# A change to a kernel

A Trainium2 kernel in Tile. Each change is traced through the code before it is run; then its result is given, and at the end why.

## The inputs

From the reference program:

~~~python
D_MODEL = 1024
BATCH = 1
SEQ = 512
DEPTH = 2
HEAD_DIM = 64
SB_HEADS = 8
SB_WIDTH = SB_HEADS * HEAD_DIM
CONV_CH = 512
CONV_WIDTH = 3
ATT_HEADS = 16
KV_HEADS = 4
GQA_REP = ATT_HEADS // KV_HEADS
ATT_WIDTH = ATT_HEADS * HEAD_DIM
KV_WIDTH = KV_HEADS * HEAD_DIM
IDX_HEADS = 8
IDX_DIM = 64
TOPK_MAX = 256
REL_BUCKETS = 32
REL_MAX_DIST = 128
FFN_HIDDEN = ((-(-8 * D_MODEL // 3) + 255) // 256) * 256
QBLOCK = 128
EPS = 1e-6
N_EVEN = (DEPTH + 1) // 2
N_ODD = DEPTH // 2
EVEN_IN = 3 * SB_WIDTH + 3 * CONV_CH
ODD_IN = ATT_WIDTH + 2 * KV_WIDTH + IDX_HEADS * IDX_DIM + IDX_DIM + IDX_HEADS
kernel_name = "hybrid_stickbreak_shortconv_dsa_block"
_drawn_inputs = setup_inputs
def setup_inputs(seed: int = 0) -> dict:
    key = jax.random.key(seed)
    ks = jax.random.split(key, 14)
    f32 = jnp.float32
    nrm = lambda k, shape, fan_in: jax.random.normal(k, shape, f32) * fan_in ** -0.5
    return {
        'x': jax.random.normal(ks[0], (BATCH, SEQ, D_MODEL), f32),
        'norm_mix': 1.0 + 0.01 * jax.random.normal(ks[1], (DEPTH, D_MODEL), f32),
        'norm_ffn': 1.0 + 0.01 * jax.random.normal(ks[2], (DEPTH, D_MODEL), f32),
        'ev_w_in': nrm(ks[3], (N_EVEN, D_MODEL, EVEN_IN), D_MODEL),
        'ev_conv_w': nrm(ks[4], (N_EVEN, CONV_WIDTH, CONV_CH), CONV_WIDTH),
        'ev_w_out': nrm(ks[5], (N_EVEN, SB_WIDTH + CONV_CH, D_MODEL), SB_WIDTH + CONV_CH),
        'od_w_in': nrm(ks[6], (N_ODD, D_MODEL, ODD_IN), D_MODEL),
        'od_q_gain': 1.0 + 0.01 * jax.random.normal(ks[7], (N_ODD, HEAD_DIM), f32),
        'od_k_gain': 1.0 + 0.01 * jax.random.normal(ks[8], (N_ODD, HEAD_DIM), f32),
        'od_w_out': nrm(ks[9], (N_ODD, ATT_WIDTH, D_MODEL), ATT_WIDTH),
        'rel_bias': 0.5 * jax.random.normal(ks[10], (REL_BUCKETS, ATT_HEADS), f32),
        'ffn_w_gate': nrm(ks[11], (DEPTH, D_MODEL, FFN_HIDDEN), D_MODEL),
        'ffn_w_up': nrm(ks[12], (DEPTH, D_MODEL, FFN_HIDDEN), D_MODEL),
        'ffn_w_down': nrm(ks[13], (DEPTH, FFN_HIDDEN, D_MODEL), FFN_HIDDEN),
    }
def setup_inputs(seed=0):
    import zlib
    import numpy as np
    out = dict(_drawn_inputs(seed))
    spreads = {}
    factors = {'norm_mix': 3.191,
     'norm_ffn': 12.887,
     'od_q_gain': 48.44,
     'od_k_gain': 54.881,
     'rel_bias': 8.0}
    for name, (base, spread) in spreads.items():
        noise = np.random.default_rng([zlib.crc32(name.encode()), seed]).standard_normal(out[name].shape)
        drawn = base * np.exp(spread * noise) if base else spread * noise
        out[name] = __import__('jax').numpy.asarray(drawn.astype(out[name].dtype))
    for name, factor in factors.items():
        out[name] = (out[name] * factor).astype(out[name].dtype)
    return out
~~~

## The kernel

This version passes the check below. Parts that the changes do not touch are left out, as marked.

~~~python
import math
from contextlib import ExitStack
import numpy as np
import concourse.bass as bass
from concourse import mybir
F32 = mybir.dt.float32
F32R = mybir.dt.float32r
ALU = mybir.AluOpType
AF = mybir.ActivationFunctionType
PSUM = bass.MemoryType.PSUM
DRAM = bass.MemoryType.DRAM
P = 128
S = 512
D = 1024
KC = D // P
TB = S // P
HID = 2816
HC = HID // P
WARM = 24
ORDER = None
RATE0, LAG0 = 0.8, 5
LAGR_FFN, LAGR_MIX = 5, 7
L1_ORDER = {mybir.EngineType.PE, mybir.EngineType.DVE, mybir.EngineType.Activation,
            mybir.EngineType.Pool}
LAG_W, LAG_KI, LAG_DOT, LAG_CH, LAG_TK, LAG_TQ, LAG_T1, LAG_N, LAG_C, LAG_LO, LAG_P, EXPS = 3, 8, 5, 4, 8, 6, 4, 8, 11, 2, 3, 1
LAG_Z = 14
LAG_K, T1P, B2, LAG_KLO, P1 = 2, 3, 'adbc', 2, 0
EARLY, SQ_ACT = 3, 0
DOT_PACE = 1
DBL_ACT, K_POOL = True, False
PACE = (4.8, 5.0, 5.3)
NORM_POOL, NORM_ACT = (1,), (3,)
Q_POOL = ((1,), (2, 3))
EPS = 1e-6
NEG = -1e30
FILL = -3e38
TAKEN = -3.4e38
ARENA_KB = 104.5
EARLY = 2
T1P = 4
LAG_K = 3
NORM_POOL = (0, 1)
NORM_ACT = (3,)
LAG_CH = 4
LAG_TQ = 5
Q_POOL = ((2,), (2, 3))
B2 = 'dbca'
LAG_N = 8
LAG_TK = 8
LAGR_FFN = 6
LAG_KLO = 1
LAG_Z = 14
LAG_W = 4
LAG_C = 11
LAG_DOT = 5
K_POOL = False
def rel_buckets():
    d = np.arange(S)
    exact = 16
    df = np.maximum(d, 1).astype(np.float32)
    large = exact + (np.log(df / np.float32(exact)).astype(np.float32)
                     / np.float32(math.log(128 / exact)) * np.float32(16)).astype(np.int32)
    b = np.where(d < exact, d, np.minimum(large, 31))
    oh = np.zeros((32, S), np.float32)
    oh[b, d] = 1.0
    return oh
class Net:
    def __init__(self, tc, I, onehot, out):
        self.tc, self.nc, self.I, self.oh, self.out = tc, tc.nc, I, onehot, out
    def R(self, off_kb, *dims):
        n = 1
        for d in dims:
            n *= d
        o = int(off_kb * 256)
        r, f = self.arena[:, o:o + n], self.arena.bitcast(F32)[:, o:o + n]
        if len(dims) == 2:
            r = r.rearrange("p (a b) -> p a b", a=dims[0])
            f = f.rearrange("p (a b) -> p a b", a=dims[0])
        elif len(dims) == 3:
            r = r.rearrange("p (a b c) -> p a b c", a=dims[0], b=dims[1])
            f = f.rearrange("p (a b c) -> p a b c", a=dims[0], b=dims[1])
        elif len(dims) == 4:
            r = r.rearrange("p (a b c d) -> p a b c d", a=dims[0], b=dims[1], c=dims[2])
            f = f.rearrange("p (a b c d) -> p a b c d", a=dims[0], b=dims[1], c=dims[2])
        return r, f
    def mm3(self, ps, wh, wl, xh, xl, first, last):
        mm = self.nc.tensor.matmul
        mm(ps, wh, xh, start=first, stop=False)
        mm(ps, wh, xl, start=False, stop=False)
        mm(ps, wl, xh, start=False, stop=last)
    def weights(self, src, kk, n, lo=None):
        if self.split_ahead:
            want, w = self.split_ahead.pop(0)
            assert want == (kk, n)
            self.after(LAG_W, self.split_next)
            return w
        return self.new_weights(src, kk, n, lo)
    def plan(self, tiles):
        self.todo, self.split_ahead = list(tiles), []
        for _ in range(2):
            self.split_next()
    def split_next(self):
        if self.todo:
            t = self.todo.pop(0)
            self.split_ahead.append((t[1:3], self.new_weights(*t)))
    def fm_tiles(self, W, col0, ncols, kc, gcols, per, pair, lo):
        tiles = []
        for b0 in range(0, ncols, gcols * pair):
            for k0 in range(0, kc, per):
                kk = min(per, kc - k0)
                for g0 in range(b0, min(b0 + gcols * pair, ncols), gcols):
                    gc = min(gcols, ncols - g0)
                    tiles.append((W[k0 * P:(k0 + kk) * P, col0 + g0:col0 + g0 + gc].rearrange(
                        "(k p) n -> p k n", p=P), kk, gc, lo))
        return tiles
    def tm_tiles(self, W, col0, kc, lo):
        return [(W[k0 * P:(k0 + 2) * P, col0:col0 + 512].rearrange("(k p) n -> p k n", p=P),
                 2, 512, lo) for k0 in range(0, kc, 2)]
    def new_weights(self, src, kk, n, lo):
        nc = self.nc
        raw = self.wraw.tile([P, kk, n], F32, name="raw", tag="raw")
        nc.sync.dma_start(raw, src)
        wh = self.wsp.tile([P, kk, n], F32R, name="wh", tag="wh")
        wl = self.wsp.tile([P, kk, n], F32R, name="wl", tag="wl")
        nc.scalar.copy(wh, raw)
        (lo or nc.vector).tensor_tensor(wl, raw, wh.bitcast(F32), op=ALU.subtract)
        return wh, wl
    def acc(self, name="acc"):
        self.turn = (self.turn + 1) % len(self.banks)
        return self.bank(self.banks[self.turn], name)
    def bank(self, tag, name):
        return self.pp.tile([P, S], F32, name=name, tag=tag, bufs=2 if tag == "z" else 1)
    def few_banks(self, few):
        self.banks = few or B2
        self.turn = -1
    def split(self, h, src, g=None, eng=None):
        nc = self.nc
        hr, hf, lr = h
        if g is None:
            nc.scalar.copy(hr, src)
            nc.vector.tensor_tensor(lr, src, hf, op=ALU.subtract)
        else:
            nc.scalar.activation(hr, src, AF.Copy, scale=g)
            nc.vector.scalar_tensor_tensor(lr, src, g, hf, op0=ALU.mult, op1=ALU.subtract)
    def proj_fm(self, W, col0, ncols, xs, evac, n0=0, lo=None, gcols=256, per=4, pair=1):
        N = S - n0
        kc = len(xs)
        for b0 in range(0, ncols, gcols * pair):
# ... lines 149 to 151 left out
            for k0 in range(0, kc, per):
                kk = min(per, kc - k0)
                for (g0, gc), pg in zip(groups, ps):
# ... lines 155 to 157 left out
                    for m in range(-(-gc // P)):
# ... lines 159 to 162 left out
                        for k in range(kk):
                            h, l = xs[k0 + k]
                            self.mm3(out, wh[:, k, c], wl[:, k, c], h[:, n0:], l[:, n0:],
                                     k0 + k == 0, k0 + k == kc - 1)
                            if k0 + k == kc - 1:
                                evac(g0 // P + m, out)
                            self.slot()
    def proj_tm(self, W, col0, xs, evac, lo=None):
        ps = [self.acc() for _ in range(TB)]
        kc = len(xs)
        mm = self.nc.tensor.matmul
        for k0 in range(0, kc, 2):
            wh, wl = self.weights(
                W[k0 * P:(k0 + 2) * P, col0:col0 + 512].rearrange("(k p) n -> p k n", p=P),
                2, 512, lo)
            for tb in range(TB):
                t = slice(tb * P, (tb + 1) * P)
                for k in range(2):
                    c = k0 + k
                    h, l = xs[c]
                    mm(ps[tb], h[:, t], wh[:, k], start=c == 0, stop=False)
                    mm(ps[tb], h[:, t], wl[:, k], start=False, stop=False)
                    mm(ps[tb], l[:, t], wh[:, k], start=False, stop=c == kc - 1)
                    if c == kc - 1:
                        evac(tb, ps[tb])
                    self.slot()
    def slot(self):
        self.slots += 1
        due = sorted((e for e in self.events if e[0] <= self.slots), key=lambda e: e[:2])
        self.events = [e for e in self.events if e[0] > self.slots]
        for e in due:
            e[2]()
        for st in self.streams:
            st[2] = min(st[2] + st[1], 2.0)
            while st[2] >= 1 and self.step(st):
                st[2] -= 1
    def step(self, st):
        if not st[3]:
            return next(st[0], False)
        with self.tc.high_priority(offset=st[3]):
            return next(st[0], False)
    def after(self, n, fn, key=0):
        self.events.append((self.slots + n, key, fn))
    def stream(self, gen, rate, ahead=0):
        st = [gen, rate, 0.0, ahead]
        self.streams.append(st)
        return st
    def drain(self, st, until=None):
        while st[0].gi_frame is not None and not (until and until()):
            self.slot()
    def stats_add(self, c):
        nc = self.nc
        if c == 0:
            nc.gpsimd.tensor_tensor(self.ssq, self.xT[:, c], self.xT[:, c], op=ALU.mult)
            return
        sq = self.cst.tile([P, S], F32, name="sqx", tag="sqx")
        if c < KC - 1:
            nc.gpsimd.tensor_tensor(sq, self.xT[:, c], self.xT[:, c], op=ALU.mult)
            nc.gpsimd.tensor_tensor(self.ssq, self.ssq, sq, op=ALU.add)
        else:
            nc.scalar.activation(sq, self.xT[:, c], AF.Square)
            nc.vector.tensor_tensor(self.ssq, self.ssq, sq, op=ALU.add)
    def newton(self, y, v, t, src=None):
        nc = self.nc
        nc.vector.tensor_tensor(t, y, y, op=ALU.mult)
        nc.vector.scalar_tensor_tensor(t, t, -0.5, v, op0=ALU.mult, op1=ALU.mult)
        nc.vector.scalar_tensor_tensor(y, t, 1.5, y, op0=ALU.add, op1=ALU.mult)
    def rstd_mm(self):
        nc = self.nc
        ps = self.bank("z", "pstat")
        nc.tensor.matmul(ps, self.ones, self.ssq, start=True, stop=True)
        v = self.cst.tile([P, S], F32, name="sqx", tag="sqx")
        nc.vector.tensor_scalar(v, ps, 1.0 / D, EPS, op0=ALU.mult, op1=ALU.add)
        nc.scalar.activation(self.rbc, v, AF.Abs_reciprocal_sqrt)
        self.newton(self.rbc, v, self.ssq)
        self.after(8, self.rstd_cols)
    def rstd_cols(self):
        nc = self.nc
        pc = self.bank("z", "pstat")
        for tb in range(TB):
            nc.tensor.matmul(pc[:, tb:tb + 1], self.rbc[0:1, tb * P:(tb + 1) * P],
                             self.ones[0:1, 0:1], start=True, stop=True)
        nc.vector.tensor_copy(self.rcol, pc[:, 0:TB])
    def setup(self):
        nc, I = self.nc, self.I
        cst = self.cst
        self.ones = cst.tile([P, P], F32, name="ones")
        nc.vector.memset(self.ones, 1.0)
        self.zero = cst.tile([P, 1], F32, name="zero")
        nc.vector.memset(self.zero, 0.0)
        self.ssq = cst.tile([P, S], F32, name="ssq")
# ... lines 254 to 256 left out
        self.eye = cst.tile([P, P], F32R, name="eye")
        nc.vector.tensor_copy(self.eye, one)
        self.ident = self.eye.bitcast(F32)
        self.xT = cst.tile([P, KC, S], F32, name="xT")
        self.rbc = cst.tile([P, S], F32, name="rbc")
        self.rcol = cst.tile([P, TB], F32, name="rcol")
        self.rq = cst.tile([P, 2 * TB], F32, name="rq")
        self.arena = cst.tile([P, int(ARENA_KB * 256)], F32R, name="arena")
        rows, self.rows2 = self.ssq[0:16, 0:P], self.ssq[0:32, P:2 * P]
        self.cols = cst.tile([P, 48], F32, name="cols")
# ... lines 267 to 273 left out
    def setup_rest(self):
        nc, I = self.nc, self.I
        rows = self.rows2
        nc.scalar.dma_start(rows[0:16, :], I["norm_ffn"].rearrange("l (c p) -> (l c) p", p=P))
        nc.scalar.dma_start(rows[16:28, :], I["ev_conv_w"][0].rearrange("w (c p) -> (w c) p", p=P))
        for j in range(2):
            nc.scalar.dma_start(rows[28:29, j * 64:(j + 1) * 64], I["od_q_gain"])
            nc.scalar.dma_start(rows[29:30, j * 64:(j + 1) * 64], I["od_k_gain"])
        ps = self.bank("z", "pstat")
        nc.tensor.transpose(ps[:, 0:30], rows[0:30, :], self.ident[0:30, 0:30])
        nc.vector.tensor_copy(self.cols[:, 16:46], ps[:, 0:30])
        nc.vector.tensor_scalar(self.cols[:, 46:47], self.cols[:, 44:45], 0.125, None, op0=ALU.mult)
    def g_mix(self, layer, c):
        return self.cols[:, layer * 8 + c:layer * 8 + c + 1]
    def g_ffn(self, layer, c):
        return self.cols[:, 16 + layer * 8 + c:16 + layer * 8 + c + 1]
    def bias_table(self):
        nc, I = self.nc, self.I
        with self.tc.tile_pool(name="bt", bufs=1) as bp:
            rb = bp.tile([32, 16], F32, name="rb")
            nc.scalar.dma_start(rb, I["rel_bias"])
            oh = bp.tile([32, S], F32, name="oh")
# ... lines 296 to 298 left out
            ft = bp.tile([16, 640], F32, name="ft")
            nc.vector.memset(ft, NEG)
            nc.vector.tensor_copy(ft[:, 127:639], ps[0:16, :])
            self.F = self.dram.tile([16, 640], F32, name="F")
            nc.scalar.dma_start(self.F, ft)
    def load_x(self, xp):
        nc = self.nc
        xr = self.I["x"].rearrange("o (b p) d -> p (o b) d", p=P)
        xt = xp.tile([P, TB, D], F32, name="x_tm")
# ... lines 308 to 318 left out
    def first_rstd(self, xp):
        nc = self.nc
        xt = self.x_tm
        ss = xp.tile([P, TB], F32, name="ss")
        junk = xp.tile([P, D], F32, name="junk")
# ... lines 324 to 327 left out
        t = xp.tile([P, TB], F32, name="t4")
# ... lines 329 to 333 left out
        dg = xp.tile([P, S], F32, name="dg")
# ... lines 335 to 341 left out
    def stack(self, dsts, ps, eng=None, lag=0):
        nc = self.nc
        rows = [(slice(64 * e, 64 * e + 64), slice(64 - 64 * e, 128 - 64 * e)) for e in range(2)]
        for (r, f), (own, oth) in zip(dsts, rows):
            nc.scalar.copy(r[own], ps[own])
        def low():
            for (r, f), (own, oth) in zip(dsts, rows):
                (eng or nc.vector).tensor_tensor(r[oth], ps[own], f[own], op=ALU.subtract)
        if lag:
            self.after(lag, low, -1)
        else:
            low()
    def qk(self, z, qs, kd, kl, e, stop=True):
        own = slice(64 * e, 64 * e + 64)
        self.nc.tensor.matmul(z, qs, kd, start=True, stop=False)
        self.nc.tensor.matmul(z, qs[own], kl[own], start=False, stop=stop)
    def stick(self, heads, keys, sp, state):
        nc = self.nc
        outs = {}
        def first(h, qb, ws):
# ... lines 362 to 367 left out
            om = sp.tile([P, nk + 1], F32, name="om", tag=f"om{qb}", bufs=1)
            be = sp.tile([P, nk], F32, name="be", tag=f"be{qb}", bufs=2)
# ... lines 370 to 381 left out
        def second(h, ws):
# ... lines 383 to 385 left out
            def turn(kbs, j):
                self.turns += 1
                pt = self.bank("tb"[self.turns % 2] if state["acc"] else "t", "pt")
                wh = sp.tile([P, S], F32R, name="wth", tag="wth", bufs=4)
                wl = sp.tile([P, S], F32R, name="wtl", tag="wtl", bufs=4)
# ... lines 391 to 399 left out
            def prod(kbs, wh, wl, place):
                for kb in kbs:
                    a = slice(place[kb], place[kb] + (TB - kb) * P)
                    v = self.vs[:, kb, h]
                    nc.tensor.matmul(po[:, kb * P:], v, wh[:, a], start=kb == 0, stop=False)
                    nc.tensor.matmul(po[:, kb * P:], v, wl[:, a], start=False, stop=kb == 2)
# ... lines 406 to 418 left out
            if e == 0:
                outs[i] = sp.tile([P, S], F32, name="o", tag="o")
            tmp = sp.tile([P, S], F32, name="ptmp", tag="ptmp")
# ... lines 422 to 444 left out
    def layer0_mix(self):
        nc, I = self.nc, self.I
        W = I["ev_w_in"][0]
        xs = self.xs
        vs, vsf = self.R(88, TB, 8, 2 * 64)
        self.vs = vs
        vv = vs.rearrange("p t h (a d) -> p t h a d", a=2)
        vvf = vsf.rearrange("p t h (a d) -> p t h a d", a=2)
        heads = []
        with self.tc.tile_pool(name="xin", bufs=1) as xp:
# ... lines 455 to 457 left out
            for k0 in range(0, KC, 2):
# ... lines 459 to 461 left out
                for m in range(4):
                    c = slice(m * P, (m + 1) * P)
                    for k in range(2):
                        h, l = xs[k0 + k]
                        self.mm3(ps[m], wh[:, k, c], wl[:, k, c], h, l, k0 + k == 0,
                                 k0 + k == KC - 1)
            self.first_rstd(xp)
            for m in range(4):
                qs = self.R(32 + 4 * m, 2, S)
                self.stack([(qs[0][:, e], qs[1][:, e]) for e in range(2)], ps[m])
                heads.append(qs[0])
        self.setup_rest()
        self.bias_table()
        with self.tc.tile_pool(name="l0", bufs=1) as sp:
            def ev_v(tb, ps):
                v = ps.rearrange("p (h d) -> p h d", d=64)
                self.split((vv[:, tb, :, 0], vvf[:, tb, :, 0], vv[:, tb, :, 1]), v,
                           g=self.rcol[:, tb:tb + 1])
            def k_proj(i):
                b = 64 + 6 * i
                (kd, kdf), kl = self.R(b, 2, S), self.R(b + 4, S)[0]
                def ev_k(m, ps):
                    kt = sp.tile([P, S], F32, name="kt", tag="ct0")
                    nc.vector.tensor_tensor(kt, ps, self.rbc, op=ALU.mult)
                    for e in range(2):
                        own, oth = slice(64 * e, 64 * e + 64), slice(64 - 64 * e, 128 - 64 * e)
                        nc.scalar.copy(kd[own, e], kt[own])
                        nc.gpsimd.tensor_copy(kd[oth, e], kt[own])
                        nc.vector.tensor_tensor(kl[own], kt[own], kdf[own, e], op=ALU.subtract)
                self.proj_fm(W, 512 + i * P, P, xs, ev_k, gcols=P, per=8)
                return kd, kl
            conv = []
            state = {"k": 0, "v": False, "acc": False}
            keys = []
            def conv_chunk(j):
                t = sp.tile([P, S], F32, name="ct", tag="ct0")
                g = sp.tile([P, S + 2], F32, name="cg", tag="cg")
                y = sp.tile([P, S], F32, name="cy", tag="cy")
                ah, ahf = self.R(48 + 4 * j, S)
                al = self.R(50 + 4 * j, S)[0]
                def ev_c(m, ps):
                    nc.vector.tensor_tensor(t, ps, self.rbc, op=ALU.mult)
                    nc.vector.tensor_tensor(t, t, self.rbc, op=ALU.mult)
                    nc.gpsimd.memset(g[:, 0:2], 0.0)
                def ev_u(m, ps):
                    nc.vector.tensor_tensor(g[:, 2:], ps, t, op=ALU.mult)
                    w = [self.cols[:, 32 + 4 * tap + j:33 + 4 * tap + j] for tap in range(3)]
                    nc.scalar.activation(y, g[:, 0:S], AF.Copy, scale=w[0])
                    nc.vector.scalar_tensor_tensor(y, g[:, 1:S + 1], w[1], y, op0=ALU.mult,
                                                   op1=ALU.add)
                    nc.vector.scalar_tensor_tensor(y, g[:, 2:S + 2], w[2], y, op0=ALU.mult,
                                                   op1=ALU.add)
                    nc.vector.tensor_tensor(y, y, self.rbc, op=ALU.mult)
                def ev_b(m, ps):
                    nc.vector.tensor_tensor(y, ps, y, op=ALU.mult)
                    self.split((ah, ahf, al), y)
                for col, ev in ((2048, ev_c), (2560, ev_u), (1536, ev_b)):
                    self.proj_fm(W, col + j * P, P, xs, ev, gcols=P, per=8)
                conv.append((ah, al))
            def more_keys():
                state["k"] += 1
            st = self.stream(self.stick(heads, keys, sp, state), RATE0)
            for i in range(4):
                keys.append(k_proj(i))
                self.after(LAG0, more_keys)
                if i == 0:
                    self.proj_tm(W, 1024, xs, ev_v)
                    self.after(LAG0, lambda: state.update(v=True))
                    self.few_banks("ad")
                    state["acc"] = True
# ... lines 532 to 537 left out
            self.residual_proj(I["ev_w_out"][0], att + conv, self.xh3,
                               lambda c: self.g_ffn(0, c), pair=2)
    def residual_proj(self, W, ins, out3, gain, scale_r=False, tmp=None, pair=1, part=False,
                      lo=None):
        nc = self.nc
        def ev(m, ps):
            if scale_r:
                t = tmp.tile([P, S], F32, name="rt", tag="ft")
                nc.vector.tensor_tensor(t, ps, self.rbc, op=ALU.mult)
                nc.vector.tensor_tensor(self.xT[:, m], self.xT[:, m], t, op=ALU.add)
            else:
                nc.vector.tensor_tensor(self.xT[:, m], self.xT[:, m], ps, op=ALU.add)
            if not part:
                self.split(out3(m), self.xT[:, m], g=gain(m))
                self.stats_add(m)
        self.proj_fm(W, 0, D, ins, ev, pair=pair, lo=lo)
        if not part:
            self.after(LAGR_MIX if scale_r else LAGR_FFN, self.rstd_mm)
    def ffn(self, layer, xs, g0):
        nc, I = self.nc, self.I
        Wg, Wu, Wd = I["ffn_w_gate"][layer], I["ffn_w_up"][layer], I["ffn_w_down"][layer]
        last = layer == 1
        with self.tc.tile_pool(name=f"ffn{layer}", bufs=2) as fp:
            extra = fp.tile([P, 8 * S], F32R, name="extra", bufs=1)
# ... lines 562 to 565 left out
            for c0 in range(0, HC, 2):
                sil = [None, None]
                def ev_g(m, ps):
                    t = fp.tile([P, S], F32, name="ft", tag="ft")
                    nc.vector.tensor_tensor(t, ps, self.rbc, op=ALU.mult)
                    s = fp.tile([P, S], F32, name="fs", tag="fs")
                    nc.scalar.activation(s, t, AF.Silu)
                    sil[m] = s
                def ev_u(m, ps):
                    p = fp.tile([P, S], F32, name="fp", tag="fp")
                    nc.vector.tensor_tensor(p, ps, sil[m], op=ALU.mult)
                    (h, hf), l = hid[c0 + m]
                    self.split((h, hf, l), p)
                self.proj_fm(Wg, c0 * P, 256, xs, ev_g)
                self.proj_fm(Wu, c0 * P, 256, xs, ev_u)
                if last and c0 < 2 * KC:
                    ps = self.bank("z", "pstat")
                    for tb in range(TB):
                        t = slice(tb * P, (tb + 1) * P)
                        nc.tensor.transpose(ps[:, t], self.xT[:, c0 // 2, t], self.ident)
                    nc.vector.tensor_copy(self.xT[:, c0 // 2], ps)
            if not last:
                self.plan(self.fm_tiles(Wd, 0, D, HC, 256, 4, 1, None) + self.l1_tiles())
                self.residual_proj(Wd, gs, self.xh3, lambda c: self.g_mix(1, c), scale_r=True,
                                   tmp=fp)
                return
            for half in range(2):
                def ev_d(tb, ps):
                    o = fp.tile([P, S], F32, name="fo", tag="fo")
                    nc.vector.scalar_tensor_tensor(
                        o.rearrange("p (c j) -> p c j", c=4), ps.rearrange("p (c j) -> p c j", c=4),
                        self.rcol[:, tb:tb + 1],
                        self.xT[:, 4 * half:4 * half + 4, tb * P:(tb + 1) * P],
                        op0=ALU.mult, op1=ALU.add)
                    eng = nc.sync if tb % 2 else nc.scalar
                    eng.dma_start(self.out[0, tb * P:(tb + 1) * P, half * 512:(half + 1) * 512], o)
                self.proj_tm(Wd, half * 512, gs, ev_d)
    def l1_tiles(self):
        nc, W, Wo = self.nc, self.I["od_w_in"][0], self.I["od_w_out"][0]
        return (self.fm_tiles(W, 2048, 72, KC, 72, KC, 1, nc.vector)
                + self.fm_tiles(W, 1536, 512, KC, 256, 4, 1, nc.vector)
                + self.tm_tiles(W, 1024, KC, nc.gpsimd) + self.tm_tiles(W, 0, KC, nc.gpsimd)
                + self.tm_tiles(W, 512, KC, nc.gpsimd)
                + self.fm_tiles(Wo[0:512], 0, D, 4, 256, 4, 1, nc.gpsimd)
                + self.fm_tiles(Wo[512:1024], 0, D, 4, 256, 4, 1, nc.vector))
    def layer1_mix(self):
        nc, I, tc = self.nc, self.I, self.tc
        W = I["od_w_in"][0]
        xs = self.xs
        lo = nc.gpsimd
        (kih, kihf), kil = self.R(32, S), self.R(34, S)[0]
        qis, qisf = self.R(36, 8, 384)
        vz, vzf = self.R(32, 4160)
        vs, vsf = self.R(32.25, TB, 4, 2, 2 * 64)
        vs, vsf = vs[:, :, :, :, 0:64], vsf[:, :, :, :, 0:64]
        (kh, khf), kl = self.R(56.5, 4, S), self.R(64.5, 4, S)[0]
        qs, qsf = self.R(72.5, 16, S)
        ah, ahf = self.R(0, KC, S)
        al = self.R(16, KC, S)[0]
        with ExitStack() as es:
            sp = es.enter_context(tc.tile_pool(name="l1", bufs=2))
            es.enter_context(tc.manual_schedule(engines=L1_ORDER))
            wide = [lambda qb=qb: sp.tile([P, 4, (qb + 1) * P], F32, name="L", tag=f"L{qb}", bufs=1)
                    for qb in range(TB)]
            score = [None] + [wide[qb]()[:, 0] for qb in (1, 2)] + [self.ssq]
            mask = [None] + [sp.tile([P, (qb + 1) * P], F32R, name=f"mask{qb}", bufs=1)
                             for qb in (1, 2, 3)]
            eye = self.eye
            wcol = sp.tile([P, 3, 8], F32, name="wcol", bufs=1)
            r2 = sp.tile([P, TB], F32, name="r2", bufs=1)
            gk = sp.tile([P, 1], F32, name="gk", bufs=1)
            nc.vector.tensor_tensor(gk, self.cols[:, 45:46], self.cols[:, 46:47], op=ALU.mult)
            Wo = I["od_w_out"][0]
            kiw = sp.tile([P, S], F32, name="kiw", tag="tmp", bufs=1)
            def ev_ki(m, ps):
                def f():
                    nc.vector.tensor_tensor(kiw[0:72], ps, self.rbc[0:72, :], op=ALU.mult)
                    for j in range(2):
                        rr = slice(64 * j, 64 * j + 64)
                        nc.scalar.copy(kih[rr], kiw[0:64, :])
                        nc.vector.tensor_tensor(kil[rr], kiw[0:64, :], kihf[0:64], op=ALU.subtract)
                self.after(LAG_KI, f)
                self.after(LAG_KI + 4, head_weights)
            def head_weights():
                pw = self.bank("z", "pstat")
                for qb in range(1, TB):
                    nc.tensor.transpose(pw[:, qb * 8:qb * 8 + 8], kiw[64:72, qb * P:(qb + 1) * P],
                                        self.ident[64:72, 64:72])
                for qb in range(1, TB):
                    nc.vector.tensor_scalar(wcol[:, qb - 1], pw[:, qb * 8:qb * 8 + 8],
                                            self.rcol[:, qb:qb + 1], 0.125 * 8 ** -0.5,
                                            op0=ALU.mult, op1=ALU.mult)
                nc.vector.tensor_tensor(r2, self.rcol, self.rcol, op=ALU.mult)
                nc.vector.tensor_scalar(r2, r2, 1.0 / 64, None, op0=ALU.mult)
            self.proj_fm(W, 2048, 72, xs, ev_ki, gcols=72, per=KC, lo=nc.vector)
            def dot(qb, h):
                nk = (qb + 1) * P
                z = self.bank("z", "z")[:, 0:nk]
                self.qk(z, qis[:, h, (qb - 1) * P:qb * P], kih[:, 0:nk], kil[:, 0:nk], h % 2)
                rl = sp.tile([P, S], F32, name="rl", tag="rb", bufs=4)[:, 0:nk]
                nc.scalar.activation(rl, z, AF.Relu)
                self.after(1, lambda: add_score(qb, h, rl), -1)
            def add_score(qb, h, rl):
                sc, w = score[qb], wcol[:, qb - 1, h:h + 1]
                if h == 0:
                    nc.vector.tensor_scalar(sc, rl, w, None, op0=ALU.mult)
                else:
                    nc.vector.scalar_tensor_tensor(sc, rl, w, sc, op0=ALU.mult, op1=ALU.add)
                if h == 7:
                    nk = (qb + 1) * P
                    d = sc[:, qb * P:nk]
                    nc.gpsimd.affine_select(out=d, in_=d, pattern=[[-1, P]],
                                            compare_op=ALU.is_ge, fill=FILL, base=0,
                                            channel_multiplier=1)
            def ev_qi(m, ps):
                self.stack([(qis[:, 2 * m + e], qisf[:, 2 * m + e]) for e in range(2)], ps)
                if m == 0:
                    dots["next"] = self.slots + LAG_DOT
                for qb in (1, 2, 3):
                    for e in range(2):
                        dots["next"] = t = max(dots["next"] + DOT_PACE, self.slots + 2)
                        self.after(int(t) - self.slots, lambda qb=qb, e=e: dot(qb, 2 * m + e))
                    dots[qb] = int(t) + 2
            dots = {}
            self.proj_fm(W, 1536, 512, xs, ev_qi, n0=P, lo=nc.vector)
            def largest(qb):
                w8[qb] = sp.tile([P, 8], F32, name=f"w8{qb}", bufs=2)
                nc.vector.max(w8[qb], score[qb])
            def take(qb, last):
                nc.vector.match_replace(out=score[qb], in_to_replace=w8[qb],
                                        in_values=score[qb], imm_value=TAKEN)
                if last:
                    nc.vector.tensor_scalar(mask[qb], score[qb], -3.2e38, NEG, op0=ALU.is_gt,
                                            op1=ALU.mult)
            w8 = {}
            for qb, pace in zip((1, 2, 3), PACE):
                for r in range(16):
                    t = dots[qb] - self.slots + int(pace * r)
                    self.after(t, lambda qb=qb: largest(qb), 5)
                    self.after(t + 1, lambda qb=qb, r=r: take(qb, r == 15), 4)
            def squares(hn, tb, ps, raw, nh):
                if tb == 0:
                    for i in "ayt":
                        hn[i] = sp.tile([P, TB, 8], F32, name="hn_" + i, bufs=1)[:, :, 0:nh]
                if nh * 64 <= SQ_ACT:
                    def part(h0):
                        junk = sp.tile([P, S], F32, name="sq", tag="tmp", bufs=1)[:, 0:64]
                        for h in range(h0, h0 + 4):
                            nc.scalar.activation(junk, raw[:, h], AF.Square,
                                                 accum_out=hn["a"][:, tb, h:h + 1])
                    for h0 in range(0, nh, 4):
                        self.after(1 + h0 // 4, lambda h0=h0: part(h0), 8)
                    return
                sq = (sp.tile([P, S], F32, name="sq", tag="tmp", bufs=1) if tb % 2 else
                      self.cst.tile([P, S], F32, name="sqx", tag="sqx"))[:, 0:nh * 64]
                nc.scalar.activation(sq, ps, AF.Square)
                self.after(1, lambda: nc.vector.tensor_reduce(
                    hn["a"][:, tb], sq.rearrange("p (h d) -> p h d", d=64),
                    axis=mybir.AxisListType.X, op=ALU.add), -1)
            def head_norm(hn, raw, dst, nh, pace):
                a, y, t = hn["a"], hn["y"], hn["t"]
                def chain():
                    nc.vector.tensor_tensor(a, a, r2.unsqueeze(2).to_broadcast([P, TB, nh]),
                                            op=ALU.mult)
                    nc.vector.tensor_scalar(a, a, EPS, None, op0=ALU.add)
                    nc.scalar.activation(y, a, AF.Abs_reciprocal_sqrt)
                def chain2():
                    self.newton(y, a, t)
                    nc.vector.tensor_tensor(y, y, self.rcol.unsqueeze(2).to_broadcast([P, TB, nh]),
                                            op=ALU.mult)
                def norm(tb):
                    nc.gpsimd.tensor_tensor(dst[tb], raw[tb],
                                            y[:, tb].unsqueeze(2).to_broadcast([P, nh, 64]),
                                            op=ALU.mult)
                self.after(2, chain, -1)
                self.after(LAG_CH, chain2, -1)
                for tb in range(TB):
                    self.after(LAG_CH + 1 + int(pace * tb), lambda tb=tb: norm(tb), 7)
                return LAG_CH + 1 + int(pace * 4)
            def turn(src, c, tag):
                pt = self.bank(tag, "pt")
                for tb in range(TB):
                    nc.tensor.transpose(pt[:, tb * P:(tb + 1) * P], src[tb][:, c * P:(c + 1) * P],
                                        self.ident)
                return pt
            def new_tiles():
                return [sp.tile([P, S], F32, name="qn", tag=f"n{tb}", bufs=1) for tb in range(TB)]
            kn, hk, h0, h1 = new_tiles(), {}, {}, {}
            def ev_kv(tb, ps):
                d = kn[tb].rearrange("p (g two d) -> p g two d", g=4, two=2)
                nc.scalar.copy(d[:, :, 1], ps[:, 0:256].rearrange("p (g d) -> p g d", d=64))
                squares(hk, tb, ps[:, 0:256], d[:, :, 1], 4)
                v = ps[:, 256:512].rearrange("p (g d) -> p g d", d=64)
                self.split((vs[:, tb, :, 0], vsf[:, tb, :, 0], vs[:, tb, :, 1]), v,
                           g=self.rcol[:, tb:tb + 1])
            self.after(LAG_Z, lambda: nc.gpsimd.memset(
                vzf.rearrange("p (n d) -> p n d", d=64)[:, ::2], 0.0))
            self.proj_tm(W, 1024, xs, ev_kv, lo=lo)
            d = [t.rearrange("p (g two d) -> p g two d", g=4, two=2) for t in kn]
            t = head_norm(hk, [t[:, :, 1] for t in d], [t[:, :, 0] for t in d], 4, 1)
            def double(tb):
                (nc.scalar.copy if DBL_ACT else nc.vector.tensor_copy)(d[tb][:, :, 1], d[tb][:, :, 0])
            def turn_k(g):
                pt = turn(kn, g, "to"[g % 2])
                if K_POOL:
                    src = sp.tile([P, S], F32, name="qt", tag="tmp", bufs=1)
                    nc.scalar.activation(src, pt, AF.Copy, scale=gk)
                    nc.scalar.copy(kh[:, g], src)
                    nc.gpsimd.tensor_tensor(kl[:, g], src, khf[:, g], op=ALU.subtract)
                    return
                nc.scalar.activation(kh[:, g], pt, AF.Copy, scale=gk)
                self.after(LAG_KLO, lambda: nc.vector.scalar_tensor_tensor(
                    kl[:, g], pt, gk, khf[:, g], op0=ALU.mult, op1=ALU.subtract), -1)
            for tb in range(TB):
                self.after(t - 3 + tb, lambda tb=tb: double(tb), -1)
            for g in range(4):
                self.after(t + LAG_TK + 2 * g, lambda g=g: turn_k(g), 2)
            def turn_q(qn, hf, c, tag):
                pt = turn(qn, c, tag)
                if c in Q_POOL[hf]:
                    src, eng = sp.tile([P, S], F32, name="qt", tag="tmp", bufs=1), nc.gpsimd
                    nc.scalar.copy(src, pt)
                else:
                    src, eng = pt, nc.vector
                self.stack([(qs[:, h], qsf[:, h]) for h in (8 * hf + 2 * c, 8 * hf + 2 * c + 1)],
                            src, eng, LAG_LO)
            q0 = [None]
            def ev_q0(tb, ps):
                if tb == 0:
                    q0[0] = new_tiles()
                nc.scalar.copy(q0[0][tb], ps)
                squares(h0, tb, ps, q0[0][tb].rearrange("p (h d) -> p h d", d=64), 8)
            self.proj_tm(W, 0, xs, ev_q0, lo=lo)
            heads = lambda ts: [t.rearrange("p (h d) -> p h d", d=64) for t in ts]
            t = head_norm(h0, heads(q0[0]), heads(q0[0]), 8, 1.7)
            for c in range(4):
                self.after(t + LAG_TQ + 2 * c, lambda c=c: turn_q(q0[0], 0, c, "to"[c % 2]), 2)
            order = [(qb, g) for g in range(4) for qb in range(TB)]
            bias, us = {}, [{} for _ in order]
            def logits(n, r):
                (qb, g), u = order[n], us[n]
                nk = (qb + 1) * P
                t = slice(qb * P, nk)
                h = 4 * g + r
                if r == 0:
                    u["mx"] = sp.tile([P, TB], F32, name="mx", bufs=3)
                    u["sm"] = sp.tile([P, TB], F32, name="sm", bufs=3)
                    u["ls"] = wide[qb]()
                if not qb:
                    bias[h] = sp.tile([P, S], F32, name="bias", tag="rb", bufs=4)
                    nc.sync.dma_start(bias[h], bass.AP(tensor=self.F.tensor,
                                                       offset=self.F.offset + h * 640,
                                                       ap=[[1, P], [1, S]]))
                z = self.bank("z", "z")[:, 0:nk]
                self.qk(z, qs[:, h, t], kh[:, g, 0:nk], kl[:, g, 0:nk], h % 2, not qb)
                if qb:
                    nc.tensor.matmul(z, eye, mask[qb], start=False, stop=True)
                nc.vector.tensor_tensor_reduce(out=u["ls"][:, r], in0=z,
                                               in1=bias[h][:, 0:nk][:, ::-1],
                                               scale=1.0, scalar=FILL, op0=ALU.add,
                                               op1=ALU.max, accum_out=u["mx"][:, r:r + 1])
            def exps(n, rs):
                ls, mx, sm = us[n]["ls"], us[n]["mx"], us[n]["sm"]
                if rs[0] == 0:
                    nc.vector.tensor_scalar(mx, mx, -1.0, None, op0=ALU.mult)
                for r in rs:
                    nc.scalar.activation(ls[:, r], ls[:, r], AF.Exp, bias=mx[:, r:r + 1],
                                         accum_out=sm[:, r:r + 1])
            def norms(n, rs):
                ls, sm = us[n]["ls"], us[n]["sm"]
                nk = (order[n][0] + 1) * P
                if rs[0] == 0:
                    nc.vector.reciprocal(sm, sm)
                for r in rs:
                    if r in NORM_POOL:
                        nc.gpsimd.tensor_tensor(ls[:, r], ls[:, r],
                                                sm[:, r:r + 1].to_broadcast([P, nk]), op=ALU.mult)
                    elif r in NORM_ACT:
                        nc.scalar.activation(ls[:, r], ls[:, r], AF.Copy, scale=sm[:, r:r + 1])
                    else:
                        nc.vector.tensor_scalar(ls[:, r], ls[:, r], sm[:, r:r + 1], None,
                                                op0=ALU.mult)
            def turn_p(n, kb):
                u = us[n]
                self.turns += 1
                pt = self.bank("tbd"[self.turns % 3], "pt")
                for r in range(4):
                    nc.tensor.transpose(pt[:, r * P:(r + 1) * P],
                                        u["ls"][:, r, kb * P:(kb + 1) * P], self.ident)
                i = self.turns % 4
                if n >= 8 and i >= 2:
                    ph, pl = (sp.tile([P, S], F32R, name="pT", tag=f"n{2 * i - 4 + j}", bufs=1)
                              for j in range(2))
                    phf = ph.bitcast(F32)
                else:
                    o = (48.25, 52.25, 8, 12)[i]
                    (ph, phf), pl = self.R(o, S), self.R(o + 2, S)[0]
                nc.scalar.copy(ph, pt)
                self.after(LAG_LO, lambda: nc.vector.tensor_tensor(pl, pt, phf, op=ALU.subtract), -1)
                u[kb] = [p.rearrange("p (c e q) -> p c e q", c=2, e=2) for p in (ph, pl)]
            def prod(n, kb):
                (qb, g), u = order[n], us[n]
                if kb == 0:
                    u["po"] = self.bank("oc"[n % 2], "po")[:, 0:256]
                o = (kb * 4 + g) * 256
                ph, pl = u[kb]
                for e in range(2):
                    vh, vl = (vz[:, c - 64 * e:c - 64 * e + 128] for c in (o + 64, o + 192))
                    self.mm3(u["po"], vh, vl, ph[:, :, e], pl[:, :, e], kb == e == 0,
                             kb == qb and e == 1)
            def keep(n):
                qb, g = order[n]
                t = slice(qb * P, (qb + 1) * P)
                c = slice(2 * g, 2 * g + 2)
                po = us[n]["po"].rearrange("p (c q) -> p c q", c=2)
                nc.scalar.copy(ah[:, c, t], po)
                self.after(LAG_K, lambda: nc.vector.tensor_tensor(
                    al[:, c, t], po, ahf[:, c, t], op=ALU.subtract), -2)
            for n, (qb, g) in enumerate(order):
                b = 4 * n + 32 - EARLY
                for r in range(4):
                    self.after(b + r, lambda n=n, r=r: logits(n, r), 0)
                for r in range(4):
                    self.after(b + 4 + r // EXPS, lambda n=n, r=r: exps(n, (r,)), 0.5)
                    self.after(b + LAG_N + r // 2, lambda n=n, r=r: norms(n, (r,)), 3)
                for kb in range(qb + 1):
                    self.after(b + LAG_C + kb, lambda n=n, kb=kb: turn_p(n, kb), 1)
                    self.after(b + LAG_C + LAG_P + kb, lambda n=n, kb=kb: prod(n, kb), 2)
                self.after(b + LAG_C + LAG_P + qb + 1, lambda n=n: keep(n), -1)
            start = self.slots + 32 - EARLY
            q1 = []
            def ev_q1(tb, ps):
                if tb == 0:
                    q1.extend(new_tiles())
                nc.scalar.copy(q1[tb], ps)
                squares(h1, tb, ps, q1[tb].rearrange("p (h d) -> p h d", d=64), 8)
            self.proj_tm(W, 512, xs, ev_q1, lo=lo)
            self.few_banks("a")
            t = head_norm(h1, heads(q1), heads(q1), 8, 1)
            for c in range(4):
                self.after(t + LAG_T1 + int(T1P * c), lambda c=c: turn_q(q1, 1, c, "a"), 4)
            while self.slots < start + 4 * 8 + LAG_C + LAG_P + 4 + P1:
                self.slot()
            out3 = [self.R(72 + 2 * c, S) + (self.R(88 + 2 * c, S)[0],) for c in range(KC)]
            half = [(ah[:, c], al[:, c]) for c in range(KC)]
            self.residual_proj(Wo[0:512], half[0:4], None, None, part=True)
            while self.slots < start + 4 * len(order) + LAG_C + LAG_P + 4:
                self.slot()
            self.few_banks(None)
            self.residual_proj(Wo[512:1024], half[4:8], lambda c: out3[c],
                               lambda c: self.g_ffn(1, c))
        self.ffn(1, [(o[0], o[2]) for o in out3], 0)
    def run(self):
        tc = self.tc
        with ExitStack() as es:
            self.cst = es.enter_context(tc.tile_pool(name="cst", bufs=1))
            self.dram = es.enter_context(tc.tile_pool(name="dram", bufs=1, space=DRAM))
            self.wraw = es.enter_context(tc.tile_pool(name="wraw", bufs=3))
            self.wsp = es.enter_context(tc.tile_pool(name="wsp", bufs=3))
            self.pp = es.enter_context(tc.tile_pool(name="pp", bufs=1, space=PSUM))
# ... lines 926 to 931 left out
            x3 = [self.R(2 * c, S) + (self.R(16 + 2 * c, S)[0],) for c in range(KC)]
            self.xh3 = lambda c: x3[c]
            self.xs = [(o[0], o[2]) for o in x3]
            self.layer0_mix()
            self.ffn(0, self.xs, 32)
            self.layer1_mix()
_INS = ['x', 'norm_mix', 'norm_ffn', 'ev_w_in', 'ev_conv_w', 'ev_w_out', 'od_w_in', 'od_q_gain',
        'od_k_gain', 'od_w_out', 'rel_bias', 'ffn_w_gate', 'ffn_w_up', 'ffn_w_down']
def kernel(**inputs):
    import concourse.bacc as _bacc
    import concourse.tile as _tile
    from concourse.bass_utils import run_bass_kernel_spmd as _run
    nc = _bacc.Bacc("TRN2", target_bir_lowering=False, num_devices=1)
    arrays, I = {}, {}
    for name in _INS:
        a = np.ascontiguousarray(inputs[name])
        arrays[f"in_{name}_dram"] = a
        I[name] = nc.dram_tensor(f"in_{name}_dram", a.shape, mybir.dt.from_np(a.dtype),
# ... lines 950 to 952 left out
    onehot = nc.dram_tensor("in_onehot_dram", oh.shape, F32, kind="ExternalInput").ap()
    out = nc.dram_tensor("out_0_dram", (1, S, D), F32, kind="ExternalOutput").ap()
# ... lines 955 to 959 left out
~~~

## The check

Each version is built for the chip and then run in the instruction-level simulator with its race detector on. The run must end, and the outputs must be finite and agree with the reference within bounds. A version can fail by a data race, a semaphore race, a deadlock, NaN or inf, wrong values, a read of memory that it has not written, or a refusal by the build. The simulator fills memory that was never written with NaN and refuses most reads of bytes that still belong to an earlier tile. Tile gives a tile its slot at its first write; tiles of one tag take their slots in the order in which the code first writes them, while other ready work may be reordered; a deadlock over slots is found when the kernel is built.

## Change 1, to the kernel above

~~~diff
--- before.py
+++ after.py
@@ -35,7 +35,7 @@
 NEG = -1e30
 FILL = -3e38
 TAKEN = -3.4e38
-ARENA_KB = 104.5
+ARENA_KB = 104
 EARLY = 2
 T1P = 4
 LAG_K = 3
@@ -615,11 +615,10 @@
         lo = nc.gpsimd
         (kih, kihf), kil = self.R(32, S), self.R(34, S)[0]
         qis, qisf = self.R(36, 8, 384)
-        vz, vzf = self.R(32, 4160)
-        vs, vsf = self.R(32.25, TB, 4, 2, 2 * 64)
-        vs, vsf = vs[:, :, :, :, 0:64], vsf[:, :, :, :, 0:64]
-        (kh, khf), kl = self.R(56.5, 4, S), self.R(64.5, 4, S)[0]
-        qs, qsf = self.R(72.5, 16, S)
+        vs, vsf = self.R(32, TB, 4, 2 * 64)
+        vs, vsf = (v.rearrange("p t g (a d) -> p t g a d", a=2) for v in (vs, vsf))
+        (kh, khf), kl = self.R(56, 4, S), self.R(64, 4, S)[0]
+        qs, qsf = self.R(72, 16, S)
         ah, ahf = self.R(0, KC, S)
         al = self.R(16, KC, S)[0]
         with ExitStack() as es:
@@ -758,8 +757,6 @@
                 v = ps[:, 256:512].rearrange("p (g d) -> p g d", d=64)
                 self.split((vs[:, tb, :, 0], vsf[:, tb, :, 0], vs[:, tb, :, 1]), v,
                            g=self.rcol[:, tb:tb + 1])
-            self.after(LAG_Z, lambda: nc.gpsimd.memset(
-                vzf.rearrange("p (n d) -> p n d", d=64)[:, ::2], 0.0))
             self.proj_tm(W, 1024, xs, ev_kv, lo=lo)
             d = [t.rearrange("p (g two d) -> p g two d", g=4, two=2) for t in kn]
             t = head_norm(hk, [t[:, :, 1] for t in d], [t[:, :, 0] for t in d], 4, 1)
@@ -853,34 +850,38 @@
                     nc.tensor.transpose(pt[:, r * P:(r + 1) * P],
                                         u["ls"][:, r, kb * P:(kb + 1) * P], self.ident)
                 i = self.turns % 4
-                if n >= 8 and i >= 2:
-                    ph, pl = (sp.tile([P, S], F32R, name="pT", tag=f"n{2 * i - 4 + j}", bufs=1)
-                              for j in range(2))
-                    phf = ph.bitcast(F32)
-                else:
-                    o = (48.25, 52.25, 8, 12)[i]
-                    (ph, phf), pl = self.R(o, S), self.R(o + 2, S)[0]
+                o = (48, 52, 40, 44)[i]
+                (ph, phf), pl = self.R(o, S), self.R(o + 2, S)[0]
                 nc.scalar.copy(ph, pt)
                 self.after(LAG_LO, lambda: nc.vector.tensor_tensor(pl, pt, phf, op=ALU.subtract), -1)
-                u[kb] = [p.rearrange("p (c e q) -> p c e q", c=2, e=2) for p in (ph, pl)]
+                u[kb] = ph, pl
             def prod(n, kb):
                 (qb, g), u = order[n], us[n]
                 if kb == 0:
-                    u["po"] = self.bank("oc"[n % 2], "po")[:, 0:256]
-                o = (kb * 4 + g) * 256
+                    u["po"] = self.bank("oc"[n % 2], "po")
+                v = vs[:, kb, g].rearrange("p a d -> p (a d)")
                 ph, pl = u[kb]
-                for e in range(2):
-                    vh, vl = (vz[:, c - 64 * e:c - 64 * e + 128] for c in (o + 64, o + 192))
-                    self.mm3(u["po"], vh, vl, ph[:, :, e], pl[:, :, e], kb == e == 0,
-                             kb == qb and e == 1)
+                nc.tensor.matmul(u["po"], v, ph, start=kb == 0, stop=False)
+                nc.tensor.matmul(u["po"], v, pl, start=False, stop=kb == qb)
             def keep(n):
                 qb, g = order[n]
                 t = slice(qb * P, (qb + 1) * P)
                 c = slice(2 * g, 2 * g + 2)
-                po = us[n]["po"].rearrange("p (c q) -> p c q", c=2)
-                nc.scalar.copy(ah[:, c, t], po)
-                self.after(LAG_K, lambda: nc.vector.tensor_tensor(
-                    al[:, c, t], po, ahf[:, c, t], op=ALU.subtract), -2)
+                po = us[n]["po"]
+                low = self.rbc[64 * (n % 2):64 * (n % 2) + 64]
+                o = sp.tile([P, 2, P], F32, name="o", bufs=1)
+                nc.scalar.copy(low, po[64:128])
+                def both():
+                    a, b = (x.rearrange("p (c e q) -> p c e q", c=2, e=2) for x in (po[0:64], low))
+                    for e in range(2):
+                        nc.vector.tensor_tensor(o[64 * e:64 * e + 64], a[:, :, e], b[:, :, e],
+                                                op=ALU.add)
+                self.after(1, both, -2)
+                def high():
+                    nc.scalar.copy(ah[:, c, t], o)
+                self.after(2, high, -2)
+                self.after(2 + LAG_K, lambda: nc.vector.tensor_tensor(
+                    al[:, c, t], o, ahf[:, c, t], op=ALU.subtract), -2)
             for n, (qb, g) in enumerate(order):
                 b = 4 * n + 32 - EARLY
                 for r in range(4):
~~~

### Trace

1. Hunks in order.
- `ARENA_KB` goes from 104.5 to 104.
- `vz`/`vzf` go. `vs` becomes `R(32, TB, 4, 128)`, `kh` moves to 56, `kl` to 64 and `qs` to 72.
- The Pool memset of `vzf` at `LAG_Z` goes.
- `turn_p` places its pairs at 48, 52, 40 and 44 KiB, with no tiles on the `n` tags.
- `prod` fills a whole bank on tag `o` or `c` with two matmuls per key block.
- `keep` uses half of `self.rbc` as `low`, plus a new tile `o` `[P,2,P]` with `bufs=1`, and spreads its work over later slots as `both`, `high` and the `al` subtract.

2. Arena map in KiB: `ah` 0–16, `al` 16–32, `vs` 4·4·128·4 B = 8, so 32–40. The pairs take 40–56, `kh` 56–64, `kl` 64–72 and `qs` 16·2 = 32, so 72–104. The end equals 104. `out3` reaches 104 and layer 0's `vs` at 88+16 also ends at 104. No access leaves the arena.

3. Does `vs` land on `kih`/`kil`/`qis` (32–48) too early? Its splits come at the last `k0` of the `W, 1024` projection, from about slot 25 of 32. The removed memset overwrote the same region at slot 14, so the writes now come later. The memset only zeroed gaps that `vz` read; no `vz` read remains. `vs` is fully written, both `a` halves, by `self.split`.

4. Product shapes: `v` is `[128 keys, 64 high | 64 low]`, `ph` is `[128, 512]` and `po` is `[128, 512]` fp32 = 2048 B, one bank. Rows 0–63 hold vh·(ph+pl) and rows 64–127 hold vl·(ph+pl); their sum is the output. For qb=0, `start` on the first matmul and `stop` on the second; for qb=3, `start` only at kb=0 and `stop` only at kb=3. Columns r = 2c+e map to chunk 2g+c, partitions 64e, as `a[:, :, e]` does.

5. Are the operands of `both` legal? `po[0:64]` is in PSUM and `low` is in SBUF at 0 or 64. The Trainium skill's vector page compares start partitions among SBUF inputs, and there is only one; likewise only one input is in PSUM. The ScalarE copy from `po[64:128]` writes fp32 to SBUF. These operands are acceptable.

6. Is `rbc` still needed? Its last layer-1 reader is `ev_ki`'s `f`; `rstd_cols` comes just ahead of it. The next use is `rstd_mm`, which rewrites it before reading, after the last projection. The scratch use closes.

7. Pair reuse: at most one turn occurs per slot (qb=3 at b+11..b+14, the next qb=0 at b+15). A pair written at s is read by `prod` at s+3 and rewritten at s+4 or later. `pt` is read last at s+2 and its bank returns three turns later. `po` is read last by `both` at latest b+19, while n+2 starts on that bank at b+22. These close.

8. Does the later `al` miss the output projection? keep(15) is at start+60+18 = start+78, so `al` is emitted at start+83. The second projection starts at start+82; its k=0 reads `half[4]`, then `slot()` reaches 83, and k=2 reads `half[6]` afterwards. For keep(7): `al` is at start+51, the projection starts at start+50, and `half[2]` is read after two slots. Both are narrow but ordered.

9. SBUF in bytes. The printed `cst` tiles give 130336 (arena 106496, xT 16384, ssq, rbc and sqx 6144, ones and eye 1024, small ones 288). `wraw` adds 12288 and `wsp` 24576. For `l1`: L 20480, masks 4608, small tiles 160+192+384+192, tmp 2048, rb 8192, n 8192, o 1024 = 45472. The total is 212672, against about 212,800 (about 208 KiB). That leaves a little over 100 bytes. Lines 254–256, where `one` originates, are left out, so a refusal cannot be asserted.

10. Tile `o` has one slot. Does each life end before the next first write? keep(n) falls at b+15+qb, its `both` at +1, `high` at +2 and `al` at 2+`LAG_K` = +5. Counting from b(0) = 30:
- n=0: keep 45, both 46, high 47, al 50.
- n=1: b=34, keep 50, both 51. `al(0)` at 50 precedes it.
- n=2: keep 55, both 56, `al(1)` at 55.
- n=3: b=42, keep 60, both 61, high 62, al 65.
- n=4: qb=0, b=46, keep 61, both 62, al 66.

From qb=3 to the next qb=0 the keeps are only one slot apart.

11. At slot 62 `high(3)` and `both(4)` share key -2; the sort is stable, so `high(3)` comes first, then `both(4)`, the first write of the second tile. `al(3)` still reads the first tile and is emitted at slot 65. Could another engine or reordering free the slot? `both` and `al` are both `nc.vector.tensor_tensor`, and `tc.manual_schedule(engines=L1_ORDER)` lists DVE, so code order holds on that queue. `both(4)` waits for the release of `o(3)`; that release needs `al(3)`; `al(3)` stands behind `both(4)` on DVE. The cycle closes. It recurs at n=7→8 and n=11→12.

12. Could `rbc` add a second cycle? keep(4) writes half 0 and keep(3) half 1, in one long-lived tile; ordinary dependencies run forward in code order. No.

13. Ranking: the single-slot `o` with a reader emitted after its successor's first write is certain in the listed order, and the build would find it. The thin space margin rests on unseen lines and comes second. The arithmetic itself appears sound. Forecast: a deadlock over the slot of `o`, found while building, first at n=3→4.

Verdict before the run: it deadlocks (chance of passing: 8 in 100).

### Result

The version deadlocked.

~~~text
DeadlockException: Deadlock detected!
Tile raw_6692 (needed by I-6693, InstDMACopy from kernel.py::122) is waiting for a slot of tag 'raw' (without tag= or offset=, a tile's tag is its name) of pool 'wraw' (bufs=3); all of that tag's slots are held by raw_6330, raw_6491, raw_6604.
Tile o_5941 (needed by I-5956, InstTensorTensor from kernel.py::877) is waiting for a slot of tag 'o' (without tag= or offset=, a tile's tag is its name) of pool 'l1' (bufs=1); all of that tag's slots are held by o_5928.
Tile z_5992 (needed by I-5993, InstMatmult from kernel.py::356) is waiting for a slot of tag 'z' (without tag= or offset=, a tile's tag is its name) of pool 'pp' (bufs=2); all of that tag's slots are held by z_5963, z_5982.
Tile bias_6215 (needed by I-6216, InstDMACopy from kernel.py::813) is waiting for a slot of tag 'rb' of pool 'l1' (bufs=4); all of that tag's slots are held by bias_5961, bias_5980, bias_5990, bias_6001.
If the tiles on a line above must be live at the same time, raise bufs= for their tag or give some of them another tag.
  line 956, in kernel: with _tile.TileContext(nc) as tc:
~~~

## Trying a fix

Steps 10 and 11 found this: `o_5941` is the tile that `both(4)` writes, `o_5928` the one `al(3)` still reads, in pool `l1` with `bufs=1`. I-5956, at line 877, is `both(4)`'s write. The `raw`, `z` and `bias` lines are likely queued behind it.

~~~diff
--- before.py
+++ after.py
@@ -870,5 +870,6 @@
                 po = us[n]["po"]
                 low = self.rbc[64 * (n % 2):64 * (n % 2) + 64]
-                o = sp.tile([P, 2, P], F32, name="o", bufs=1)
+                oc = 256 * (n % 2)
+                o = self.ssq[:, oc:oc + 256].rearrange("p (c q) -> p c q", c=2)
                 nc.scalar.copy(low, po[64:128])
                 def both():
~~~

The halves of `ssq` alternate, needing no slot and giving back 1024 B, where `bufs=2` would exceed step 9's few spare bytes. Block n's subtract is at b+20+qb, the next write of that half at b+24 or later. `score[3]` is finished before n=3 reads `mask[3]` at start+12; the first scratch write is at start+16. The last subtract, start+83, precedes `stats_add(0)` at start+85. The risk is a fault behind the deadlock, in left-out lines or `low`. Chance of passing: 87 in 100.

The patched version passed the check.

The run confirms that the version with `o` in halves of `ssq` passes, though not on a chip. The patch cures the fault and keeps the change whole; only the private tile goes, so `stats_add(0)` now follows the last subtracts. That it comes at start+85 rests partly on left-out lines of `proj_fm`. That block 4 and block 3 own the two named tiles is an inference, since no n is printed. No other printed place needs mending.

## Why change 1 failed

The deciding rule comes from the check's description: a tile takes its slot at its first write, and tiles of one tag are first written in code order. A reader issued after its successor's first write on the same ordered queue therefore never frees a single slot. Before the change `keep` had no such tile: `al` was computed straight from `po`, whose banks alternate between tags `o` and `c`.

On a chip. The build stops while the instructions are being ordered, so no program exists and nothing reaches a chip.

The trace in hindsight. The trace's forecast was right, and steps 10 and 11 decided it. Step 11 leans on the meaning of `tc.manual_schedule`, which no printed line defines; the result bears it out. Step 8 leans partly on left-out lines of `proj_fm`, and step 9 on lines 254–256.

Step 9's sum recounts to 212672 bytes, a little over 100 under about 212,800. The message shows no space refusal. The patched version drops the 1024-byte tile, so its pass does not test that margin. It leaves the changed products, placements and `rbc` scratch as they were, and it passed the check with them.

To carry over. When a change adds a single-slot tile whose work is spread over later scheduled slots, compare each instance's last read with the next instance's first write at the closest pair of instances, here qb=3 to qb=0, not only at the first trips.
